# A change to a kernel

A Trainium2 kernel in Tile for eight cores. Each change is traced through the code before it is run; then its result is given, and at the end why.

## The inputs

From the reference program:

~~~python
D_MODEL = 2048
BATCH = 1
SEQ = 256
DEPTH = 1
HEAD_DIM = 128
N_ATTN_HEADS = 8
ATTN_WIDTH = N_ATTN_HEADS * HEAD_DIM
CONV_CHANNELS = D_MODEL - ATTN_WIDTH
CONV_GROUPS = 8
MIX_WIDTH = ATTN_WIDTH + CONV_CHANNELS
IN_COLS = 3 * ATTN_WIDTH + 2 * CONV_CHANNELS
MOBA_BLOCK = 256
MOBA_TOPK = 3
Q_CHUNK = 64
CONV_WIDTH = 31
D_FF = 4 * D_MODEL
RMS_EPS = 1e-6
LN_EPS = 1e-5
kernel_name = 'hybrid_moba_conformer_layer'
_drawn_inputs = setup_float32
def setup_float32(seed: int = 0) -> dict:
    key = jax.random.key(0)
    ks = jax.random.split(key, 14)
    f32 = jnp.float32
    def nrm(k, shape, scale):
        return jax.random.normal(k, shape, f32) * scale
    def gain(k, shape):
        return 1.0 + 0.02 * jax.random.normal(k, shape, f32)
    return {
        'x': nrm(ks[0], (BATCH, SEQ, D_MODEL), 1.0),
        'g_mix_pre': gain(ks[1], (DEPTH, D_MODEL)),
        'w_in': nrm(ks[2], (DEPTH, D_MODEL, IN_COLS), D_MODEL ** -0.5),
        'b_glu': nrm(ks[3], (DEPTH, 2 * CONV_CHANNELS), 0.02),
        'w_dw': nrm(ks[4], (DEPTH, CONV_WIDTH, CONV_CHANNELS), CONV_WIDTH ** -0.5),
        'b_dw': nrm(ks[5], (DEPTH, CONV_CHANNELS), 0.02),
        'ln_conv_g': gain(ks[6], (DEPTH, CONV_CHANNELS)),
        'ln_conv_b': nrm(ks[7], (DEPTH, CONV_CHANNELS), 0.02),
        'w_out': nrm(ks[8], (DEPTH, MIX_WIDTH, D_MODEL), MIX_WIDTH ** -0.5),
        'g_mix_post': gain(ks[9], (DEPTH, D_MODEL)),
        'g_ffn_pre': gain(ks[10], (DEPTH, D_MODEL)),
        'w_ff1': nrm(ks[11], (DEPTH, D_MODEL, D_FF), D_MODEL ** -0.5),
        'w_ff2': nrm(ks[12], (DEPTH, D_FF, D_MODEL), D_FF ** -0.5),
        'g_ffn_post': gain(ks[13], (DEPTH, D_MODEL)),
    }
def setup_float32(seed=0):
    import zlib
    import numpy as np
    out = dict(_drawn_inputs(seed))
    spreads = {}
    factors = {'g_mix_pre': 3.007,
     'b_glu': 3.7,
     'ln_conv_g': 12.554,
     'ln_conv_b': 13.633,
     'g_mix_post': 3.733,
     'g_ffn_pre': 13.565,
     'g_ffn_post': 17.232,
     'b_dw': 5.899}
    for name, (base, spread) in spreads.items():
        noise = np.random.default_rng([zlib.crc32(name.encode()), seed]).standard_normal(out[name].shape)
        drawn = base * np.exp(spread * noise) if base else spread * noise
        out[name] = __import__('jax').numpy.asarray(drawn.astype(out[name].dtype))
    for name, factor in factors.items():
        out[name] = (out[name] * factor).astype(out[name].dtype)
    return out
def setup_inputs():
    return {k: jnp.asarray(v).astype(jnp.bfloat16) for k, v in setup_float32(0).items()}
~~~

## The kernel

This version passes the check below.

~~~python
import concourse.tile as tile
import concourse.bass as bass
from concourse import mybir
from concourse.libnrt import PhysicalAddress, logical_to_physical_core_id
import numpy as np
G = [list(range(8))]
ALL = ("core_a", "core_b", "hbm")
F32 = mybir.dt.float32
BF = mybir.dt.bfloat16
AF = mybir.ActivationFunctionType
OP = mybir.AluOpType
AX = mybir.AxisListType
ET = mybir.EngineType
RMS_EPS = 1e-6
LN_EPS = 1e-5
QSCALE = 128.0 ** -0.5
def input_shard_spec():
    return {
        "x": (None, None, "hbm"),
        "g_mix_pre": (None, "hbm"),
        "w_dw": (None, None, ALL),
        "b_dw": (None, ALL),
        "ln_conv_g": (None, ALL),
        "ln_conv_b": (None, ALL),
        "w_ff1": (None, None, ALL),
        "w_ff2": (None, ALL, None),
    }
def peers(arm):
    base = arm.logical - arm.logical % 8
    return [PhysicalAddress.from_phys(logical_to_physical_core_id(base + r, arm.node_id_4), node_id=arm.node_id_4)
            for r in range(8)]
def kernel(tc, ins, outs):
    nc = tc.nc
    V, A, P, T = nc.vector, nc.scalar, nc.gpsimd, nc.tensor
    out = outs[0]
    def after(inst, dep):
        tc.add_manual_dep(
            inst.ins, dep.ins.name,
            mybir.DependencyInfo(mybir.DependencyClass.Sync, mybir.DependencyReason.DATA),
            reason="load order")
        return inst
    slopes = nc.inline_tensor(
        np.repeat((2.0 ** -np.arange(1.0, 9.0))[:, None], 128, 1).astype(np.float32), name="slopes")
    with tc.sbuf_pool(name="sb", bufs=1) as sb, \
         tc.psum_pool(name="acc", bufs=4) as pacc, \
         tc.psum_pool(name="tr", bufs=1) as ptr, \
         tc.psum_pool(name="sm", bufs=3) as psm, \
         tc.manual_schedule(engines={ET.PE, ET.DVE, ET.Activation, ET.Pool, ET.SP}):
        def t_(shape, dt, name):
            return sb.tile(list(shape), dt, name=name)
        def acc():
            return pacc.tile([128, 512], F32, name="acc")
        def small():
            return psm.tile([128, 512], F32, name="sm")
        def ttr():
            return ptr.tile([128, 1024], BF, name="pt")
        xh = t_([128, 2, 1024], BF, "xh")
        xv = ins["x"][0].rearrange("(i p) d -> p i d", p=128)
        vecg = t_([8, 128], BF, "vecg")
        vecw = t_([31, 128], BF, "vecw")
        vecb = t_([5, 128], BF, "vecb")
        nc.scalar.dma_start(out=xh[:, :, 0:512], in_=xv[:, :, 0:512])
        nc.scalar.dma_start(out=vecg[:], in_=ins["g_mix_pre"][0].rearrange("(k p) -> k p", p=128))
        nc.scalar.dma_start(out=xh[:, :, 512:1024], in_=xv[:, :, 512:1024])
        nc.scalar.dma_start(out=vecw[:], in_=ins["w_dw"][0])
        pid = nc.sync.partition_id()
        par, pair = pid % 2, pid // 2
        win = t_([128, 5, 8, 256], BF, "win")
        wv = ins["w_in"][0].rearrange("(k p) c -> p k c", p=128)
        SEG = {"val": 3, "gate": 4, "k": 1, "q": 0, "v": 2}
        def load_win(s, hf):
            return nc.sync.dma_start(out=win[:, SEG[s], 4 * hf:4 * hf + 4, :],
                                     in_=wv[:, bass.ds(par * 8 + 4 * hf, 4), bass.ds(pair * 256 + SEG[s] * 1024, 256)])
        load_win("gate", 0)
        load_win("gate", 1)
        load_win("val", 0)
        load_win("val", 1)
        nc.sync.dma_start(out=vecb[0:1, :], in_=ins["b_dw"][:, :])
        nc.sync.dma_start(out=vecb[1:2, :], in_=ins["ln_conv_g"][:, :])
        nc.sync.dma_start(out=vecb[2:3, :], in_=ins["ln_conv_b"][:, :])
        nc.sync.dma_start(out=vecb[3:5, :],
                          in_=ins["b_glu"][0].rearrange("(s c) -> s c", s=2)[:, bass.ds(pid * 128, 128)])
        A.preload_act_table_set("natural_log_exp_and_others")
        slope = t_([128, 1], F32, "slope")
        vpar = V.partition_id() % 2
        identf = t_([128, 128], F32, "identf")
        ident = t_([128, 128], BF, "ident")
        P.memset(identf[:], 0.0)
        P.affine_select(out=identf[:], in_=identf[:], pattern=[[-1, 128]], compare_op=OP.not_equal,
                        fill=1.0, base=0, channel_multiplier=1)
        P.tensor_copy(ident[:], identf[:])
        onesf = t_([128, 128], F32, "onesf")
        P.memset(onesf[:], 1.0)
        ones_mean = t_([8, 128], F32, "ones_mean")
        P.memset(ones_mean[:], 1.0 / 1024)
        onesb = t_([128, 1], BF, "onesb")
        P.memset(onesb[:], 1.0)
        eps_r = t_([128, 1], F32, "eps_r")
        P.memset(eps_r[:], RMS_EPS)
        eps_l = t_([128, 1], F32, "eps_l")
        P.memset(eps_l[:], LN_EPS)
        hp = [t_([128, 158], BF, f"hp{i}") for i in range(2)]
        P.memset(hp[0][:, 0:30], 0.0)
        sel = t_([128, 144], BF, "sel")
        P.memset(sel[:], 0.0)
        dist = t_([128, 256], F32, "dist")
        perm = t_([128, 128], BF, "perm")
        sel8 = t_([8, 16, 8], BF, "sel8")
        selr = t_([128, 16], F32, "selr")
        msum = t_([128, 16, 8], F32, "msum")
        def consts2():
            P.iota(dist[:], pattern=[[1, 256]], base=-128, channel_multiplier=-1, allow_small_or_imprecise_dtypes=True)
            P.affine_select(out=dist[:], in_=dist[:], pattern=[[-1, 256]], compare_op=OP.is_ge,
                            fill=-1e30, base=128, channel_multiplier=1)
        def consts3():
            identf_ct = identf[:].rearrange("p (r t) -> p t r", t=16)
            V.tensor_reduce(out=selr[:], in_=identf_ct, axis=AX.X, op=OP.add)
            V.tensor_copy(sel[:, 7:135].rearrange("p (t c) -> p t c", c=8)[:, :, 0], selr[:])
            V.tensor_reduce(out=selr[:], in_=identf[:].rearrange("p (t c) -> p t c", c=8), axis=AX.X, op=OP.add)
            V.tensor_scalar(out=msum[:], in0=selr[:].unsqueeze(2).broadcast_to([128, 16, 8]), scalar1=1.0 / 2048,
                            scalar2=None, op0=OP.mult)
            V.tensor_copy(perm[:].rearrange("p (t c) -> p c t", c=8), ident[:].rearrange("p (c t) -> p c t", t=16))
            V.tensor_copy(sel8[:], ident[0:8, 0:8].unsqueeze(1).broadcast_to([8, 16, 8]))
        ssr = t_([128, 4], F32, "ssr")
        rvg = [t_([128, 256], BF, f"rvg{i}") for i in range(2)]
        rkq = [t_([128, 256], BF, f"rkq{i}") for i in range(2)]
        rv = [t_([128, 128], BF, f"rv{i}") for i in range(2)]
        stg = [t_([8, 256], F32, f"stg{i}") for i in range(2)]
        rb = [t_([128, 4, 512], BF, f"rb{i}") for i in range(2)]
        rf = rb
        hT = [[t_([128, 8, 128], BF, f"hT{i}{j}") for j in range(2)] for i in range(2)]
        w1 = t_([128, 2, 2, 8, 512], BF, "w1")
        fin = [w1[:, 0, i].rearrange("p c n -> p (c n)")[:, 0:2048].rearrange("p (r n) -> p r n", r=8) for i in range(2)]
        xo2 = t_([128, 2, 256], BF, "xo")
        shared = [ssr] + rvg + rkq + rv + stg + rb + hT[0] + hT[1] + [w1, xo2]
        with tc.collective(replica_groups=G, shared_outs=[s[:] for s in shared], sems=30) as cc:
            sems = list(cc.sems)
            def send(dst, src, **kw):
                s = sems.pop(0)
                inc = cc.remote_dma_broadcast_einops(dst, src, remote_sem=s, **kw)
                return cc.wait_inc(s, inc, acquire=[dst])
            class Group:
                def __init__(self, *dsts):
                    self.sem, self.inc, self.dsts = sems.pop(0), 0, dsts
                def send(self, dst, src, **kw):
                    self.inc += cc.remote_dma_broadcast_einops(dst, src, remote_sem=self.sem, **kw)
                def wait(self):
                    cc.wait_inc(self.sem, self.inc, acquire=list(self.dsts))
            def pair_send(items):
                use = [sems.pop(0) for _ in items]
                for arm in tc.SwitchCoreId([ET.Pool], n=128):
                    ps = peers(arm)
                    r = arm.logical % 8
                    q = ps[r ^ 1]
                    assert q.die_id == ps[r].die_id
                    for (dst, src), s in zip(items, use):
                        cc.remote_dma_fused([bass.RemoteDMATransfer(
                            dma_engine_mask=0xffff, src=src(r % 2),
                            dst=bass.Dst(dst, rid=q.rid, pnc=q.pnc, write_sem=s.sem))])
                for (dst, src), s in zip(items, use):
                    cc.wait_inc(s, 16, acquire=[dst])
            warm = t_([128, 512], BF, "warm")
            V.memset(warm[:], 0.0)
            def keep_warm(n):
                pw = small()
                for _ in range(n):
                    T.matmul(pw[:], lhsT=warm[:, 0:128], rhs=warm[:], start=True, stop=True)
            keep_warm(3)
            pts = [ttr(), psm.tile([128, 1024], BF, name="sm")]
            def trans(ks):
                for k in ks:
                    for i in range(2):
                        T.transpose(pts[k // 4][:, 256 * (k % 4) + 128 * i:256 * (k % 4) + 128 * i + 128],
                                    xh[:, i, 128 * k:128 * k + 128], ident[:])
            trans(range(0, 1))
            pv = small()
            T.matmul(pv[:, 0:8], lhsT=vecg[:], rhs=ident[0:8, 0:8], start=True, stop=True)
            trans(range(1, 5))
            pvw = small()
            T.matmul(pvw[:, 0:31], lhsT=vecw[:], rhs=ident[0:31, 0:31], start=True, stop=True)
            trans(range(5, 8))
            vt = t_([128, 8], F32, "vt")
            vw = t_([128, 31], F32, "vw")
            vb = t_([128, 5], F32, "vb")
            bval, bgate = vb[:, 3:4], vb[:, 4:5]
            bdw, lng, lnb = vb[:, 0:1], vb[:, 1:2], vb[:, 2:3]
            def vec_b():
                p = small()
                T.matmul(p[:, 0:5], lhsT=vecb[:], rhs=ident[0:5, 0:5], start=True, stop=True)
                V.tensor_copy(vb[:], p[:, 0:5])
            xT = t_([128, 8, 256], BF, "xT")
            ssq = t_([128, 2, 2], F32, "ssq")
            sqj = t_([128, 512], BF, "sqj")
            sqv = t_([128, 512], BF, "sqv")
            wd = t_([128, 31, 128], BF, "wd")
            taps = list(range(31))
            def build_wd(eng, n):
                for t in [taps.pop(0) for _ in range(n)]:
                    if eng is A:
                        A.activation(out=wd[:, t, :], in_=ident[:], func=AF.Copy, scale=vw[:, t:t + 1])
                    else:
                        eng.tensor_scalar(out=wd[:, t, :], in0=ident[:], scalar1=vw[:, t:t + 1], scalar2=None, op0=OP.mult)
            def sq(eng, g, i):
                xs = xh[:, i, 512 * g:512 * g + 512]
                if eng is V:
                    return V.scalar_tensor_tensor(out=sqv[:], in0=xs, scalar=1.0, in1=xs, op0=OP.mult, op1=OP.mult,
                                                  accum_out=ssq[:, g, i:i + 1])
                return A.activation(out=sqj[:], in_=xs, func=AF.Square, accum_out=ssq[:, g, i:i + 1])
            sq(V, 0, 0)
            sq(A, 0, 1)
            V.tensor_copy(vt[:], pv[:, 0:8])
            for k in range(4):
                if k == 1:
                    V.tensor_copy(vw[:], pvw[:, 0:31])
                V.tensor_scalar(out=xT[:, k, :], in0=pts[0][:, 256 * k:256 * k + 256], scalar1=vt[:, k:k + 1],
                                scalar2=None, op0=OP.mult)
            sq(A, 1, 0)
            for k in range(4, 8):
                A.activation(out=xT[:, k, :], in_=pts[1][:, 256 * (k - 4):256 * (k - 4) + 256], func=AF.Copy, scale=vt[:, k:k + 1])
            sq_last = sq(V, 1, 1)
            build_wd(P, 2)
            build_wd(V, 2)
            ssq2 = ssq[:].rearrange("p g i -> p (g i)")
            svg = [t_([128, 2, 2, 128], BF, f"svg{i}") for i in range(2)]
            skq = [t_([128, 2, 2, 128], BF, f"skq{i}") for i in range(2)]
            sv = [t_([128, 2, 128], BF, f"sv{i}") for i in range(2)]
            pvg = [None, None]
            pkq = [None, None]
            pvv = [None, None]
            def proj(p, seg, i, k0, k1, fresh=False):
                for b in range(2):
                    for k in range(k0, k1):
                        T.matmul(p[:, 256 * i + 128 * b:256 * i + 128 * b + 128],
                                 lhsT=win[:, SEG[seg], k, 128 * b:128 * b + 128], rhs=xT[:, k, 128 * i:128 * i + 128],
                                 start=((i == 0 or fresh) and b == 0 and k == 0), stop=(k == 7), skip_group_check=True)
            def proj_v(i):
                p = pvv[i] = acc()
                for k in range(8):
                    if k == 4:
                        yield None
                    T.matmul(p[:, 0:256], lhsT=xT[:, k, 128 * i:128 * i + 128], rhs=win[:, SEG["v"], k, :],
                             start=(k == 0), stop=(k == 7))
            rsb = t_([128, 256], F32, "rsb")
            rs = t_([128, 2], F32, "rs")
            lnr = t_([128, 2], F32, "lnr")
            diag = t_([128, 2, 128], F32, "diag")
            def rbc(i, n):
                return rsb[:, 128 * i:128 * i + 128].unsqueeze(1).broadcast_to([128, n, 128])
            def evac_seg(dst, p, j, i, scale=None):
                src = p[:, 256 * i:256 * i + 256].rearrange("p (b t) -> p b t", b=2)
                if scale is None:
                    return V.tensor_tensor(out=dst[:, :, j, :], in0=src, in1=rbc(i, 2), op=OP.mult)
                return V.scalar_tensor_tensor(out=dst[:, :, j, :], in0=src, scalar=scale, in1=rbc(i, 2),
                                              op0=OP.mult, op1=OP.mult)
            def evac_raw(e, i, j, p):
                src = p[:, 256 * i:256 * i + 256].rearrange("p (b t) -> p b t", b=2)
                return (A.copy if e is A else V.tensor_copy)(svg[i][:, :, j, :], src)
            def send_vg(i, js):
                sl = slice(128 * js[0], 128 * js[-1] + 128)
                pair_send([(rvg[i][:, sl], lambda b: svg[i][:, 1 - b].rearrange("p s t -> p (s t)")[:, sl])])
            pval, pgate = [None, None], [None, None]
            pgate[0] = acc()
            proj(pgate[0], "gate", 0, 0, 4, True)
            proj(pgate[0], "gate", 0, 4, 8, True)
            pval[0] = acc()
            proj(pval[0], "val", 0, 0, 8, True)
            pair_send([(ssr[:], lambda b: ssq2)])
            build_wd(P, 2)
            build_wd(A, 5)
            build_wd(V, 4)
            d = evac_raw(V, 0, 1, pgate[0])
            send_vg(0, (1,))
            build_wd(P, 2)
            after(load_win("k", 0), sq_last)
            after(load_win("k", 1), d)
            sst = t_([128, 4], F32, "sst")
            V.tensor_tensor(out=sst[:], in0=ssq2, in1=ssr[:], op=OP.add)
            V.tensor_tensor(out=sst[:, 0:2], in0=sst[:, 0:2], in1=sst[:, 2:4], op=OP.add)
            vec_b()
            pgate[1] = acc()
            proj(pgate[1], "gate", 1, 0, 4, True)
            d = evac_raw(A, 0, 0, pval[0])
            send_vg(0, (0,))
            def rms_b(i):
                prs = small()
                V.tensor_scalar(out=diag[:, i, :], in0=identf[:], scalar1=sst[:, i:i + 1], scalar2=None, op0=OP.mult)
                T.matmul(prs[:, 0:128], lhsT=onesf[:], rhs=diag[:, i, :], start=True, stop=True)
                A.activation(out=rsb[:, 128 * i:128 * i + 128], in_=prs[:, 0:128], func=AF.Ln, scale=1.0 / 2048, bias=eps_r[:])
                A.activation(out=rsb[:, 128 * i:128 * i + 128], in_=rsb[:, 128 * i:128 * i + 128], func=AF.Exp, scale=-0.5)
            rms_b(0)
            rms_b(1)
            build_wd(P, 3)
            after(load_win("q", 0), d)
            load_win("q", 1)
            load_win("v", 0)
            load_win("v", 1)
            proj(pgate[1], "gate", 1, 4, 8, True)
            vg = [t_([128, 2, 128], F32, f"vg{i}") for i in range(2)]
            eg = [t_([128, 128], F32, f"eg{i}") for i in range(2)]
            def vg_sum(i, s):
                own = svg[i][:, bass.ds(vpar, 1)].rearrange("p o s t -> p (o s) t")[:, s, :]
                V.tensor_tensor(out=vg[i][:, s, :], in0=own, in1=rvg[i][:, 128 * s:128 * s + 128], op=OP.add)
                return V.tensor_tensor(out=vg[i][:, s, :], in0=vg[i][:, s, :], in1=rsb[:, 128 * i:128 * i + 128], op=OP.mult)
            def glu(i):
                vg_sum(i, 1)
                yield V.tensor_scalar(out=eg[i][:], in0=vg[i][:, 1, :], scalar1=bgate, scalar2=-40.0, op0=OP.add, op1=OP.max)
                A.activation(out=eg[i][:], in_=eg[i][:], func=AF.Exp, scale=-1.0)
                A.activation(out=eg[i][:], in_=eg[i][:], func=AF.Ln, bias=1.0)
                yield A.activation(out=eg[i][:], in_=eg[i][:], func=AF.Exp, scale=-1.0)
                yield vg_sum(i, 0)
                yield V.scalar_tensor_tensor(out=hp[i][:, 30:158], in0=vg[i][:, 0, :], scalar=bval, in1=eg[i][:],
                                             op0=OP.add, op1=OP.mult)
            yb = [t_([128, 2, 128], BF, f"yb{i}") for i in range(2)]
            y = [t_([128, 128], F32, f"y{i}") for i in range(2)]
            st = [t_([1, 256], F32, f"st{i}") for i in range(2)]
            pcv = [None, None]
            def conv(i):
                p = pcv[i] = acc()
                for t in range(31):
                    T.matmul(p[:, 0:128], lhsT=wd[:, t, :], rhs=hp[i][:, t:t + 128], start=(t == 0), stop=(t == 30))
                    if t in (6, 18):
                        yield None
                yield None
                A.activation(out=yb[i][:, 0, :], in_=p[:, 0:128], func=AF.Identity, bias=bdw)
                yield A.activation(out=yb[i][:, 1, :], in_=p[:, 0:128], func=AF.Square, bias=bdw)
            def conv_y(i):
                V.tensor_scalar(out=y[i][:], in0=pcv[i][:, 0:128], scalar1=bdw, scalar2=None, op0=OP.add)
            def stats(i):
                p = small()
                T.matmul(p[0:1, 0:256], lhsT=onesb[:], rhs=yb[i][:].rearrange("p a t -> p (a t)"), start=True, stop=True)
                d = V.tensor_copy(st[i][:], p[0:1, 0:256])
                send(stg[i][:], st[i][:], repeat="R p f -> S (R p) f")
                return d
            def proj_k(i):
                proj(pk, "k", i, 0, 8)
            def evac_k(i):
                return evac_seg(skq[i], pk, 0, i)
            def proj_q(i):
                proj(pq, "q", i, 0, 8)
            def evac_q(i):
                return evac_seg(skq[i], pq, 1, i, QSCALE)
            def send_kqv(i):
                pair_send([(rkq[i][:], lambda b: skq[i][:, 1 - b].rearrange("p s t -> p (s t)")),
                           (rv[i][:], lambda b: sv[i][:, 1 - b])])
            kq = [t_([128, 2, 128], BF, f"kq{i}") for i in range(2)]
            vtk = [t_([128, 128], BF, f"v{i}") for i in range(2)]
            def kq_sum(i):
                own = skq[i][:, bass.ds(vpar, 1)].rearrange("p o s t -> p (o s) t")
                V.tensor_tensor(out=kq[i][:], in0=own, in1=rkq[i][:].rearrange("p (s t) -> p s t", s=2), op=OP.add)
            def v_evac(i):
                return A.activation(out=sv[i][:].rearrange("p b d -> p (b d)"), in_=pvv[i][:, 0:256], func=AF.Copy, scale=rs[:, i:i + 1])
            def v_sum(i):
                own = sv[i][:, bass.ds(vpar, 1)].rearrange("p o d -> p (o d)")
                V.tensor_tensor(out=vtk[i][:], in0=own, in1=rv[i][:], op=OP.add)
            mix = [[t_([128, 128], BF, f"mix{i}{s}") for s in range(2)] for i in range(2)]
            pbf = [None, None]
            def scores(i):
                n = 128 * (i + 1)
                ps = small()
                for b in range(i + 1):
                    T.matmul(ps[:, 128 * b:128 * b + 128], lhsT=kq[i][:, 1, :], rhs=kq[b][:, 0, :], start=True, stop=True)
                yield None
                s_ = t_([128, n], F32, f"s{i}")
                V.scalar_tensor_tensor(out=s_[:], in0=dist[:, 256 - n:256], scalar=slope[:], in1=ps[:, 0:n],
                                       op0=OP.mult, op1=OP.add)
                m_ = t_([128, 1], F32, f"m{i}")
                yield V.tensor_reduce(out=m_[:], in_=s_[:], axis=AX.X, op=OP.max, negate=True)
                sm_ = t_([128, 1], F32, f"sum{i}")
                yield A.activation(out=s_[:], in_=s_[:], func=AF.Exp, bias=m_[:], accum_out=sm_[:])
                r_ = t_([128, 1], F32, f"r{i}")
                V.reciprocal(r_[:], sm_[:])
                p_ = pbf[i] = t_([128, n], BF, f"p{i}")
                yield V.tensor_scalar(out=p_[:], in0=s_[:], scalar1=r_[:], scalar2=None, op0=OP.mult)
            def lnorm(i):
                pl = small()
                yield T.matmul(pl[:, 0:256], lhsT=ones_mean[:], rhs=stg[i][:], start=True, stop=True)
                msq = t_([128, 128], F32, f"msq{i}")
                var = t_([128, 128], F32, f"var{i}")
                yield A.activation(out=msq[:], in_=pl[:, 0:128], func=AF.Square)
                V.scalar_tensor_tensor(out=var[:], in0=msq[:], scalar=-1.0, in1=pl[:, 128:256], op0=OP.mult, op1=OP.add)
                V.tensor_scalar(out=var[:], in0=var[:], scalar1=0.0, scalar2=None, op0=OP.max)
                yield V.tensor_tensor(out=y[i][:], in0=y[i][:], in1=pl[:, 0:128], op=OP.subtract)
                A.activation(out=var[:], in_=var[:], func=AF.Ln, bias=eps_l[:])
                yield A.activation(out=var[:], in_=var[:], func=AF.Exp, scale=-0.5)
                V.scalar_tensor_tensor(out=y[i][:], in0=y[i][:], scalar=lng, in1=var[:], op0=OP.mult, op1=OP.mult)
                yield V.tensor_scalar(out=y[i][:], in0=y[i][:], scalar1=lnb, scalar2=-40.0, op0=OP.add, op1=OP.max)
                A.activation(out=msq[:], in_=y[i][:], func=AF.Exp, scale=-1.0)
                A.activation(out=msq[:], in_=msq[:], func=AF.Ln, bias=1.0)
                yield A.activation(out=msq[:], in_=msq[:], func=AF.Exp, scale=-1.0)
                yield V.tensor_tensor(out=mix[i][1][:], in0=y[i][:], in1=msq[:], op=OP.mult)
            def attend(i):
                n = 128 * (i + 1)
                pp = psm.tile([128, 1024], BF, name="sm")
                for b in range(i + 1):
                    T.transpose(pp[:, 128 * b:128 * b + 128], pbf[i][:, 128 * b:128 * b + 128], ident[:])
                yield None
                pT = t_([128, n], BF, f"pT{i}")
                yield V.tensor_copy(pT[:], pp[:, 0:n])
                po = small()
                for b in range(i + 1):
                    T.matmul(po[:, 0:128], lhsT=vtk[b][:], rhs=pT[:, 128 * b:128 * b + 128], start=(b == 0), stop=(b == i))
                yield None
                yield V.tensor_copy(mix[i][0][:], po[:, 0:128])
            def run(*gens):
                gens = list(gens)
                last = None
                while gens:
                    for g in list(gens):
                        try:
                            last = next(g)
                        except StopIteration:
                            gens.remove(g)
                return last
            wo = t_([128, 2, 2048], BF, "wo")
            spid = pid
            def load_wo(s):
                return nc.sync.dma_start(out=wo[:, s, :], in_=ins["w_out"][0][bass.ds(spid * 128 + s * 1024, 128), :])
            xo = t_([128, 2, 256], BF, "xop")
            xab = t_([64, 2, 2, 256], BF, "xab")
            gpm = t_([128, 256], BF, "gpm")
            gff = t_([128, 256], BF, "gff")
            gfp = t_([128, 256], BF, "gfp")
            def load_own():
                for b in range(2):
                    for i in range(2):
                        nc.sync.dma_start(out=xab[:, b, i, :],
                                          in_=ins["x"][0][bass.ds(pair * 32 + 16 * b + 128 * i, 16), :].rearrange("t (c n) -> c t n", c=4))
            def send_own():
                s_ = sems.pop(0)
                for arm in tc.SwitchCoreId([ET.Pool], n=128):
                    ps = peers(arm)
                    r = arm.logical % 8
                    b = r % 2
                    for w, q in ((b, ps[r]), (1 - b, ps[r ^ 1])):
                        cc.remote_dma_fused([bass.RemoteDMATransfer(
                            dma_engine_mask=0xffff, src=xab[:, w].rearrange("p i n -> p (i n)"),
                            dst=bass.Dst(xo2[64 * b:64 * b + 64].rearrange("p i n -> p (i n)"), rid=q.rid, pnc=q.pnc,
                                         write_sem=s_.sem))])
                cc.wait_inc(s_, 32, acquire=[xo2[:]])
            gv = t_([8, 3, 256], BF, "gv")
            def load_gains():
                for n, nm in enumerate(("g_mix_post", "g_ffn_pre", "g_ffn_post")):
                    nc.sync.dma_start(out=gv[:, n, :], in_=ins[nm][0].rearrange("(c n) -> c n", c=8))
            def spread_gains():
                p = small()
                for n, o in enumerate((p[:, 0:256], p[:, 256:512])):
                    T.matmul(o, lhsT=sel8[:].rearrange("g t c -> g (t c)"), rhs=gv[:, n, :], start=(n == 0), stop=True,
                             skip_group_check=True)
                yield None
                A.copy(gpm[:], p[:, 0:256])
                yield A.copy(gff[:], p[:, 256:512])
                yield V.tensor_tensor(out=gg[:], in0=gpm[:], in1=gff[:], op=OP.mult)
            def spread_last():
                p = small()
                T.matmul(p[:, 0:256], lhsT=sel8[:].rearrange("g t c -> g (t c)"), rhs=gv[:, 2, :], start=True, stop=True)
                yield None
                yield A.copy(gfp[:], p[:, 0:256])
            def pre_mid():
                p = small()
                T.matmul(p[:], lhsT=perm[:], rhs=xo2[:].rearrange("p i n -> p (i n)"), start=True, stop=True)
                yield None
                yield A.copy(xo[:].rearrange("p i n -> p (i n)"), p[:])
                yield V.tensor_tensor(out=xgf[:], in0=xo[:], in1=gff[:].unsqueeze(1).broadcast_to([128, 2, 256]), op=OP.mult)
            w1v = ins["w_ff1"][0].rearrange("(c j p) f -> p j c f", p=128, j=2)
            w2 = t_([128, 4, 8, 512], BF, "w2")
            w2v = ins["w_ff2"][0].rearrange("(k p) c -> p k c", p=128)
            def load_w1(hf, q):
                j, c0 = q // 2, 4 * (q % 2)
                return nc.sync.dma_start(out=w1[:, hf, j, c0:c0 + 4], in_=w1v[:, j, c0:c0 + 4, 512 * hf:512 * hf + 512])
            def load_w2(c, hf):
                return nc.sync.dma_start(out=w2[:, c, 4 * hf:4 * hf + 4, :],
                                         in_=w2v[:, 4 * hf:4 * hf + 4, 512 * c:512 * c + 512])
            so = [t_([128, 4, 512], BF, f"so{i}") for i in range(2)]
            pops = [None, None]
            def oproj(i, s, cs=range(4)):
                if s == 0 and cs[0] == 0:
                    pops[i] = [acc(), acc(), acc(), small()]
                for c in cs:
                    T.matmul(pops[i][c][:], lhsT=mix[i][s][:], rhs=wo[:, s, 512 * c:512 * c + 512],
                             start=(s == 0), stop=(s == 1))
            def oevac(i):
                g = Group(rb[i][:, 0:3])
                for c in range(4):
                    if c == 3:
                        g3 = Group(rb[i][:, 3])
                        g.wait()
                        g = g3
                    if c % 2:
                        e = A.copy(so[i][:, c, :], pops[i][c][:])
                    else:
                        e = V.tensor_copy(so[i][:, c, :], pops[i][c][:])
                    g.send(rb[i][:, c, :], so[i][:, c, :], rearrange="R (S t) n -> S (R t) n")
                    yield e
                g.wait()
            def rsum(py, recv, c):
                for hh in range(2):
                    off = 2 * c + hh
                    m = T.matmul(py[:, 0:256], lhsT=sel[:, 7 - off:135 - off], rhs=recv[:, c, 256 * hh:256 * hh + 256],
                                 start=(c == 0 and hh == 0), stop=(c == 3 and hh == 1))
                return m
            gg = t_([128, 256], F32, "gg")
            xgf = t_([128, 2, 256], F32, "xgf")
            yg = [t_([128, 256], F32, f"yg{i}") for i in range(2)]
            ygf = t_([128, 256], F32, "ygf")
            h = [t_([128, 256], F32, f"h{i}") for i in range(2)]
            sqo = t_([128, 256], BF, "sqo")
            ss1 = t_([128, 2], F32, "ss1")
            ss2 = t_([128, 2], F32, "ss2")
            ss3 = t_([128, 2], F32, "ss3")
            l1 = [t_([128, 2], F32, f"l1{i}") for i in range(2)]
            l2 = [t_([128, 4], F32, f"l2{i}") for i in range(2)]
            l3 = [t_([128, 2], F32, f"l3{i}") for i in range(2)]
            hg = [t_([128, 256], BF, f"hg{i}") for i in range(2)]
            fT = [t_([128, 2, 128], BF, f"fT{i}") for i in range(2)]
            msum2 = msum[:].rearrange("p t c -> p (t c)")
            pys = [None, None]
            def osum(i):
                py = pys[i] = small()
                for c in range(4):
                    if c == 3:
                        yield m
                    m = rsum(py, rb[i], c)
                yield m
                return m
            def mid(i):
                py = pys[i]
                yield A.activation(out=sqo[:], in_=py[:, 0:256], func=AF.Square, accum_out=ss1[:, i:i + 1])
                yield V.tensor_tensor(out=ygf[:], in0=py[:, 0:256], in1=gg[:], op=OP.mult)
                pm = small()
                T.matmul(pm[:, 0:1], lhsT=msum2, rhs=ss1[:, i:i + 1], start=True, stop=True)
                A.activation(out=l1[i][:, 0:1], in_=pm[:, 0:1], func=AF.Ln, bias=eps_r[:])
                A.activation(out=l1[i][:, 1:2], in_=l1[i][:, 0:1], func=AF.Exp, scale=-0.5)
                yield None
                yield V.scalar_tensor_tensor(out=hg[i][:], in0=ygf[:], scalar=l1[i][:, 1:2], in1=xgf[:, i, :], op0=OP.mult, op1=OP.add)
                pth = ttr()
                for j in range(2):
                    T.transpose(pth[:, 128 * j:128 * j + 128], hg[i][:, 128 * j:128 * j + 128], ident[:])
                for j in range(2):
                    d = (V.tensor_copy if j else A.copy)(fT[i][:, j, :].rearrange("p (c t) -> p t c", t=16),
                               pth[:, 128 * j:128 * j + 128].rearrange("p (t c) -> p t c", c=8))
                    send(hT[i][j][:], fT[i][:, j, :], repeat="R p f -> S p R f")
                yield d
                V.tensor_tensor(out=yg[i][:], in0=py[:, 0:256], in1=gpm[:], op=OP.mult)
                V.scalar_tensor_tensor(out=h[i][:], in0=yg[i][:], scalar=l1[i][:, 1:2], in1=xo[:, i, :], op0=OP.mult, op1=OP.add)
                yield A.activation(out=sqo[:], in_=h[i][:], func=AF.Square, accum_out=ss2[:, i:i + 1])
                pm2 = small()
                T.matmul(pm2[:, 0:1], lhsT=msum2, rhs=ss2[:, i:i + 1], start=True, stop=True)
                A.activation(out=l2[i][:, 0:1], in_=pm2[:, 0:1], func=AF.Ln, bias=eps_r[:])
                A.activation(out=l2[i][:, 1:2], in_=l2[i][:, 0:1], func=AF.Exp, scale=-2.0)
                yield V.tensor_scalar(out=l2[i][:, 2:3], in0=l2[i][:, 0:1], scalar1=-1.0, scalar2=None, op0=OP.mult)
            act = [t_([128, 8, 128], BF, f"act{i}") for i in range(2)]
            xhf = xh[:].rearrange("p i d -> p (i d)").bitcast(F32)
            rl = [xhf[:, 512 * b:512 * b + 512] for b in range(2)]
            def ff1(i, hf):
                bank = acc()
                for j in range(2):
                    for c in range(8):
                        rhs = hT[i][j][:, :, 16 * c:16 * c + 16]
                        for m in range(4):
                            mm = T.matmul(bank[:, 128 * m:128 * m + 128],
                                          lhsT=w1[:, hf, j, c, 128 * m:128 * m + 128], rhs=rhs,
                                          start=(j == 0 and c == 0 and m == 0), stop=(j == 1 and c == 7),
                                          skip_group_check=True)
                        if c % 4 == 3:
                            yield mm
                r_ = rl[hf]
                A.activation(out=r_, in_=bank[:], func=AF.Relu)
                yield V.tensor_tensor(out=act[i][:, 4 * hf:4 * hf + 4, :].rearrange("p m t -> p (m t)"), in0=r_, in1=r_, op=OP.mult)
            sf = so
            def ff2(i, c, grp, fine=False):
                ps = [acc(), acc()]
                def mms(hh, ms):
                    for m in ms:
                        T.matmul(ps[hh][:, 0:256], lhsT=act[i][:, m, :], rhs=w2[:, c, m, 256 * hh:256 * hh + 256],
                                 start=(m == 0), stop=(m == 7))
                def fin_(hh):
                    o = 256 * hh
                    (V.tensor_copy if hh else A.copy)(sf[i][:, c, o:o + 256], ps[hh][:, 0:256])
                    if fine:
                        grp.send(rf[i][:, c, o:o + 256], sf[i][:, c, o:o + 256], rearrange="R (S t) n -> S (R t) n")
                if fine:
                    for hh in range(2):
                        mms(hh, range(8))
                        fin_(hh)
                    return
                mms(0, range(4))
                mms(1, range(4))
                mms(0, range(4, 8))
                fin_(0)
                mms(1, range(4, 8))
                fin_(1)
                grp.send(rf[i][:, c, :], sf[i][:, c, :], rearrange="R (S t) n -> S (R t) n")
            fo = hg
            fg = ygf
            pfs = [None, None]
            def fsum(i, cs):
                if pfs[i] is None:
                    pfs[i] = small()
                for c in cs:
                    rsum(pfs[i], rf[i], c)
            def fnorm(i):
                pf = pfs[i]
                A.activation(out=sqo[:], in_=pf[:, 0:256], func=AF.Square, accum_out=ss3[:, i:i + 1])
                V.tensor_tensor(out=fg[:], in0=pf[:, 0:256], in1=gfp[:], op=OP.mult)
                yield None
                pm3 = small()
                T.matmul(pm3[:, 0:1], lhsT=msum2, rhs=ss3[:, i:i + 1], start=True, stop=True)
                A.activation(out=l3[i][:, 0:1], in_=pm3[:, 0:1], func=AF.Ln, scale=l2[i][:, 1:2], bias=eps_r[:])
                A.activation(out=l3[i][:, 1:2], in_=l3[i][:, 0:1], func=AF.Exp, scale=-0.5, bias=l2[i][:, 2:3])
                V.scalar_tensor_tensor(out=fo[i][:], in0=fg[:], scalar=l3[i][:, 1:2], in1=h[i][:], op0=OP.mult, op1=OP.add)
                for q in range(2):
                    ps = slice(64 * q, 64 * q + 64)
                    send(fin[i][ps], fo[i][ps], repeat="R p f -> S p R f")
                ov = out[0][128 * i:128 * i + 128, :].rearrange("(r t) (c n) -> t c r n", t=16, c=8)
                for q in range(2):
                    ps = slice(64 * q, 64 * q + 64)
                    nc.sync.dma_start(out=ov[8 * q:8 * q + 8].rearrange("t c r n -> (t c) r n"), in_=fin[i][ps])
            nc.sync.dma_start(out=slope[:], in_=slopes[:, :].rearrange("h p -> p h")[:, bass.ds(pid, 1)])
            load_gains()
            load_wo(0)
            load_own()
            gl0, gl1 = glu(0), glu(1)
            next(gl0)
            next(gl0)
            evac_raw(V, 1, 1, pgate[1])
            next(gl0)
            pval[1] = acc()
            proj(pval[1], "val", 1, 0, 8, True)
            build_wd(V, 1)
            next(gl0)
            build_wd(A, 3)
            build_wd(V, len(taps))
            pk = acc()
            proj(pk, "k", 0, 0, 4)
            cv0, cv1 = conv(0), conv(1)
            next(cv0)
            next(cv0)
            next(cv0)
            V.tensor_copy(hp[1][:, 0:30], hp[0][:, 128:158])
            evac_raw(V, 1, 0, pval[1])
            send_vg(1, (0, 1))
            consts2()
            consts3()
            next(gl1)
            proj(pk, "k", 0, 4, 8)
            next(cv0)
            next(cv0, None)
            stats(0)
            evac_k(0)
            pq = acc()
            proj_q(0)
            next(gl1)
            conv_y(0)
            next(gl1)
            d = evac_q(0)
            after(load_wo(1), d)
            load_w1(0, 0)
            load_w1(0, 1)
            pair_send([(rkq[0][:], lambda b: skq[0][:, 1 - b].rearrange("p s t -> p (s t)"))])
            next(gl1)
            A.activation(out=lnr[:], in_=sst[:, 0:2], func=AF.Ln, scale=1.0 / 2048, bias=eps_r[:])
            A.activation(out=rs[:], in_=lnr[:], func=AF.Exp, scale=-0.5)
            pv0, pv1 = proj_v(0), proj_v(1)
            next(pv0)
            next(pv0, None)
            v_evac(0)
            pair_send([(rv[0][:], lambda b: sv[0][:, 1 - b])])
            send_own()
            sc0, sc1 = scores(0), scores(1)
            sg, sl, pmd = spread_gains(), spread_last(), pre_mid()
            ln0, ln1 = lnorm(0), lnorm(1)
            at0, at1 = attend(0), attend(1)
            next(ln0)
            kq_sum(0)
            next(ln0)
            next(sc0)
            next(ln0)
            proj_k(1)
            next(sc0)
            next(ln0)
            next(sc0)
            next(sg)
            next(ln0)
            next(sc0)
            next(at0)
            next(at0)
            next(sg)
            evac_k(1)
            proj_q(1)
            v_sum(0)
            next(at0)
            next(cv1)
            next(cv1)
            next(at0)
            next(ln0)
            next(sg)
            evac_q(1)
            pair_send([(rkq[1][:], lambda b: skq[1][:, 1 - b].rearrange("p s t -> p (s t)"))])
            oproj(0, 0)
            next(ln0)
            oproj(0, 1)
            oe0, oe1 = oevac(0), oevac(1)
            for _ in range(4):
                d = next(oe0)
            after(load_w1(0, 2), d)
            next(oe0, None)
            next(cv1)
            next(pmd)
            kq_sum(1)
            next(cv1)
            next(cv1, None)
            next(pv1)
            d = stats(1)
            conv_y(1)
            after(load_w1(0, 3), d)
            next(pmd)
            next(sc1)
            next(pv1, None)
            v_evac(1)
            pair_send([(rv[1][:], lambda b: sv[1][:, 1 - b])])
            next(sc1)
            next(pmd)
            os0, os1 = osum(0), osum(1)
            next(os0)
            next(os0)
            m0, m1 = mid(0), mid(1)
            next(m0)
            next(m0)
            keep_warm(1)
            next(m0)
            next(sc1)
            next(ln1)
            next(m0)
            keep_warm(2)
            d = next(m0)
            after(load_w1(1, 0), d)
            load_w1(1, 1)
            next(ln1)
            next(sc1)
            keep_warm(3)
            next(at1)
            next(ln1)
            next(ln1)
            next(at1)
            v_sum(1)
            keep_warm(2)
            next(at1)
            next(at1)
            next(ln1)
            next(ln1)
            keep_warm(2)
            oproj(1, 0)
            f0, f1 = ff1(0, 0), ff1(0, 1)
            next(f0)
            next(ln1)
            oproj(1, 1)
            for _ in range(4):
                d = next(oe1)
            next(oe1, None)
            after(load_w1(1, 2), d)
            load_w1(1, 3)
            load_w2(0, 0)
            load_w2(0, 1)
            next(f0)
            next(m0)
            next(f0)
            next(f0)
            next(m0)
            next(f0)
            next(os1)
            next(os1)
            next(m1)
            next(m1)
            next(f1)
            next(m1)
            next(m1)
            next(f1)
            d = next(m1)
            after(load_w2(1, 0), d)
            load_w2(1, 1)
            load_w2(2, 0)
            load_w2(2, 1)
            load_w2(3, 0)
            load_w2(3, 1)
            next(m1)
            next(sl)
            next(sl)
            run(f1)
            g0 = Group(rf[0][:])
            ff2(0, 0, g0)
            next(m1)
            run(ff1(1, 0))
            run(ff1(1, 1))
            for c in range(1, 4):
                ff2(0, c, g0)
            g0.wait()
            g1, g2 = Group(rf[1][:, 0:3]), Group(rf[1][:, 3])
            ff2(1, 0, g1)
            fsum(0, range(4))
            fn0, fn1 = fnorm(0), fnorm(1)
            next(fn0)
            ff2(1, 1, g1)
            next(fn0, None)
            ff2(1, 2, g1)
            g1.wait()
            ff2(1, 3, g2, True)
            fsum(1, range(3))
            g2.wait()
            fsum(1, (3,))
            run(fn1)
~~~

## The check

Each version is built for the chip and then run in the instruction-level simulator with its race detector on. The run must end, and the outputs must be finite and agree with the reference within bounds. A version can fail by a data race, a semaphore race, a deadlock, NaN or inf, wrong values, a read of memory that it has not written, or a refusal by the build. The simulator fills memory that was never written with NaN and refuses most reads of bytes that still belong to an earlier tile. Tile gives a tile its slot at its first write; tiles of one tag take their slots in the order in which the code first writes them, while other ready work may be reordered; a deadlock over slots is found when the kernel is built.

## Change 1, to the kernel above

~~~diff
--- before.py
+++ after.py
@@ -474,7 +474,7 @@
             pops = [None, None]
             def oproj(i, s, cs=range(4)):
                 if s == 0 and cs[0] == 0:
-                    pops[i] = [acc(), acc(), acc(), small()]
+                    pops[i] = [acc(), acc(), acc() if i else small(), small()]
                 for c in cs:
                     T.matmul(pops[i][c][:], lhsT=mix[i][s][:], rhs=wo[:, s, 512 * c:512 * c + 512],
                              start=(s == 0), stop=(s == 1))
@@ -628,6 +628,9 @@
             proj(pval[1], "val", 1, 0, 8, True)
             build_wd(V, 1)
             next(gl0)
+            evac_raw(A, 1, 0, pval[1])
+            send_vg(1, (0, 1))
+            consts2()
             build_wd(A, 3)
             build_wd(V, len(taps))
             pk = acc()
@@ -637,29 +640,26 @@
             next(cv0)
             next(cv0)
             V.tensor_copy(hp[1][:, 0:30], hp[0][:, 128:158])
-            evac_raw(V, 1, 0, pval[1])
-            send_vg(1, (0, 1))
-            consts2()
+            next(gl1)
             consts3()
-            next(gl1)
             proj(pk, "k", 0, 4, 8)
             next(cv0)
             next(cv0, None)
             stats(0)
+            next(gl1)
+            A.activation(out=lnr[:], in_=sst[:, 0:2], func=AF.Ln, scale=1.0 / 2048, bias=eps_r[:])
+            A.activation(out=rs[:], in_=lnr[:], func=AF.Exp, scale=-0.5)
             evac_k(0)
             pq = acc()
             proj_q(0)
-            next(gl1)
-            conv_y(0)
-            next(gl1)
             d = evac_q(0)
+            pair_send([(rkq[0][:], lambda b: skq[0][:, 1 - b].rearrange("p s t -> p (s t)"))])
             after(load_wo(1), d)
             load_w1(0, 0)
             load_w1(0, 1)
-            pair_send([(rkq[0][:], lambda b: skq[0][:, 1 - b].rearrange("p s t -> p (s t)"))])
+            conv_y(0)
             next(gl1)
-            A.activation(out=lnr[:], in_=sst[:, 0:2], func=AF.Ln, scale=1.0 / 2048, bias=eps_r[:])
-            A.activation(out=rs[:], in_=lnr[:], func=AF.Exp, scale=-0.5)
+            next(gl1)
             pv0, pv1 = proj_v(0), proj_v(1)
             next(pv0)
             next(pv0, None)
@@ -670,8 +670,8 @@
             sg, sl, pmd = spread_gains(), spread_last(), pre_mid()
             ln0, ln1 = lnorm(0), lnorm(1)
             at0, at1 = attend(0), attend(1)
+            kq_sum(0)
             next(ln0)
-            kq_sum(0)
             next(ln0)
             next(sc0)
             next(ln0)
@@ -679,31 +679,31 @@
             next(sc0)
             next(ln0)
             next(sc0)
-            next(sg)
             next(ln0)
             next(sc0)
+            proj_q(1)
+            next(ln0)
+            v_sum(0)
             next(at0)
             next(at0)
-            next(sg)
-            evac_k(1)
-            proj_q(1)
-            v_sum(0)
             next(at0)
-            next(cv1)
-            next(cv1)
             next(at0)
             next(ln0)
             next(sg)
-            evac_q(1)
-            pair_send([(rkq[1][:], lambda b: skq[1][:, 1 - b].rearrange("p s t -> p (s t)"))])
             oproj(0, 0)
-            next(ln0)
             oproj(0, 1)
             oe0, oe1 = oevac(0), oevac(1)
             for _ in range(4):
                 d = next(oe0)
             after(load_w1(0, 2), d)
             next(oe0, None)
+            next(sg)
+            evac_k(1)
+            evac_q(1)
+            pair_send([(rkq[1][:], lambda b: skq[1][:, 1 - b].rearrange("p s t -> p (s t)"))])
+            next(sg)
+            next(cv1)
+            next(cv1)
             next(cv1)
             next(pmd)
             kq_sum(1)
~~~

### Trace

1. The diff, hunk by hunk.
   - `oproj`: for i=0 the third accumulator moves from tag "acc" (4 banks) to "sm" (3 banks). For i=1 it is unchanged.
   - `evac_raw(A, 1, 0, pval[1])`, `send_vg(1, (0, 1))` and `consts2()` move ahead of the remaining `build_wd` calls. The copy goes from V to A.
   - `next(gl1)`, `conv_y(0)`, the `lnr`/`rs` activations, the rkq[0] send and the `load_wo(1)` group are reordered.
   - `kq_sum(0)` goes before the first `next(ln0)`.
   - `proj_q(1)`, `v_sum(0)`, the `sg` steps, `evac_k(1)`, `evac_q(1)`, the rkq[1] send and conv(1) are moved around `oproj(0, …)`.

2. Acc slots up to pvv[0]. The first writes are pgate0, pval0, pgate1, pval1, which fill four banks. pk takes a bank freed by `evac_raw(V, 0, 1, pgate[0])` and pcv0 uses pval0's, read by A. pq needs pgate1's, freed by `evac_raw(V, 1, 1, …)`. pvv0 needs pval1's, freed by the moved A copy. All these readers come earlier in the code. Held now: pk, pcv0, pq, pvv0.

3. Does `oproj(0, 0)` find acc banks while pk and pq are still unread? `evac_k(1)` and `evac_q(1)` now come after `oevac(0)`. pcv0's last readers are the yb activations and `conv_y(0)`; pvv0's is `v_evac(0)`. All precede, so two banks are free and exactly two acc tiles are requested. The former three would have needed a bank of pk or pq.

4. Could slots rotate by index, so that the ninth acc tile must take pk's? In the unaltered tail, `pys[0]` stays live through more than three later "sm" tiles (pm, warm tiles, attend's pp) before `yg` reads it. A strict rotation of three would block there, and that code passes. Slots therefore come from the free ones, and step 3 stands.

5. Sm slots. stats(0)'s tile is freed by its V copy. pl0 is written at ln0 step 1 and last read by the `op=OP.subtract` line at step 3. ps0 is freed by sc0 step 2. pp and po are freed by the V copies at at0 steps 2 and 4. `next(sg)` then takes one bank, and pops[0][2] and pops[0][3] take the other two: 3 of 3. Is another sm tile written before a release? `oevac(0)` allocates none; its V copy c=2 and A copy c=3 free two, and the next `next(sg)` copies gpm and gff and frees the third. Only then does `next(pmd)` request one. No cycle.

6. conv(1) asks for acc after `oevac(0)`, `evac_k(1)` and `evac_q(1)`, so banks are free. pvv1 follows the same way, and pops[1] keeps its old mix.

7. Generator counts. ln0: 1, 2, 3, 4, 5, 6 (after `proj_q(1)`), 7 (after at0), so mix[0][1] is written before `oproj(0, 1)`. at0 gets four steps, so mix[0][0] is written. gl1 gets four: one before `consts3()`, one after `stats(0)`, two after `conv_y(0)`; hp[1] is thus written before `next(cv1)`. sg gets three, with gff ready before pmd's third step reads it. cv1 gets 2+1+1+1, as its yields require.

8. Moved reads. `send_vg(1, …)` reads both s halves of svg[1]: s=1 from V's earlier copy, s=0 from A's. gl1 starts after that send. rkq[0] is sent after both `evac_k(0)` and `evac_q(0)`, before `kq_sum(0)`. `v_sum(0)` follows the rv[0] send and precedes at0's third step. rs is written before `v_evac(0)`. sel8 comes from `consts3()` before `next(sg)`; dist precedes sc0. rkq[1] is sent after both evacuations and before `kq_sum(1)`.

9. Does `proj_q(1)` lose flag state? It writes pq columns 256–511 with start false. The PSUM page of the Trainium skill says the group's first start clears the whole bank's bits and unset bits overwrite. proj_q(0) did that, and no later start hits pq. `evac_q(0)` reading the bank precedes `proj_q(1)`; Tile serializes this same-bank pair, which closes the collision question.

10. New operands: an A copy from fp32 PSUM to bf16 SBUF, which ScalarE may do. A full 512-column fp32 "sm" tile is 2 KiB, one bank, so pops[0][2] fits.

11. Semaphores: no send is added or removed, so the count against 30 stays. Each pop yields its own semaphore, and the order is the same on all cores, so peers agree. `d` is `evac_q(0)` at `after(load_wo(1), d)` and the last oe0 copy at `load_w1(0, 2)`; both precede their loads.

12. Weighing: no fault followed. The riskiest point is the full sm pool at `oproj(0, 0)`, closed by `oevac(0)` and the second `next(sg)` reading all three banks before another sm tile is written. The forecast is a pass.

Verdict before the run: it passes the check (chance of passing: 90 in 100).

### Result

The version passed the check.

## Why change 1 passed

A near version deadlocked:

~~~text
concourse.bass_interp.DeadlockException: Deadlock detected!
Tile acc_1655 (needed by I-1659, InstMatmult from kernel.py::479) is waiting for a slot of tag 'acc' (without tag= or offset=, a tile's tag is its name) of pool 'acc' (bufs=4); all of that tag's slots are held by acc_1028, acc_1653, acc_1654, acc_956.
If the tiles on a line above must be live at the same time, raise bufs= for their tag or give some of them another tag.
Core 0, ins I-1660, InstMatmult from kernel.py::479 deadlocked waiting for instruction I-1659, InstMatmult from kernel.py::479 to start in instruction I-1660
[cut]
~~~

From that version to this one:

~~~diff
--- before.py
+++ after.py
@@ -475,5 +475,5 @@
             def oproj(i, s, cs=range(4)):
                 if s == 0 and cs[0] == 0:
-                    pops[i] = [acc(), acc(), acc(), small()]
+                    pops[i] = [acc(), acc(), acc() if i else small(), small()]
                 for c in cs:
                     T.matmul(pops[i][c][:], lhsT=mix[i][s][:], rhs=wo[:, s, 512 * c:512 * c + 512],
~~~

The riskiest place is `oproj(0, 0)`. The change moves `evac_k(1)` and `evac_q(1)` behind `oevac(0)`, while `proj_k(1)` and `proj_q(1)` stay ahead of `oproj`. So `pk` and `pq` still hold two of the four 'acc' slots when `pops[0]` is first written.

The line that keeps this right is `acc() if i else small()`: for i=0 only two accumulators come from 'acc', and the other two come from 'sm'.

The near version keeps a third `acc()`. Its message says acc_1655 waits while acc_1028, acc_1653, acc_1654 and acc_956 hold all slots. acc_1653 and acc_1654 are likely the first two `pops[0]` tiles, and acc_956 and acc_1028 likely `pk` and `pq`. Their last readers come later on VectorE, behind the `oevac(0)` copies that need the blocked matmuls. The rule comes from the message: a first write waits until a slot of its tag is released.

The 'sm' side holds three of three: the `spread_gains` tile and two `pops[0]` tiles. `oevac(0)` and the second `next(sg)` read them before another 'sm' tile is written. The kernel before the change allowed three `acc()` because both evacuations preceded `oproj(0, 0)`.

On a chip. No chip run of this version is shown, and a pass in the simulator leaves that open.

The trace in hindsight. The forecast was right, for the right cause. Step 3 decided it: it found two free 'acc' banks, two requests, and that the former three "would have needed a bank of pk or pq", which the near version's deadlock bears out. Step 5 closes the cost in 'sm': one `spread_gains` tile plus two `pops[0]` tiles make three, all read before `next(pmd)`. The generator counts in step 7 recount correctly: seven for ln0, four for at0, four for gl1, three for sg, five for cv1. Step 4 inferred from the tail that slots are taken from the free ones rather than by index; the pass fits that inference. The result settles the slot question for both pools in this build.

To carry over. When a reordering moves the last reader of a PSUM tile behind the first writes of later tiles of the same tag, recount the live tiles of that tag at those writes. If one is retagged to make room, recount the receiving tag too.
